# A change to a kernel

A Trainium2 kernel in raw Bass. Each change is traced through the code before it is run; then its result is given, and at the end why.

## The inputs

From the reference program:

~~~python
D_MODEL = 1024
BATCH = 1
SEQ = 256
DEPTH = 2
GRID_W = 64
CTX_LEN = 256
HEAD_DIM = 64
ROPE_THETA = 10000.0
NORM_EPS = 1e-6
NEG_INF = -1e30
SWA_HEADS = 8
SWA_KV_HEADS = 2
WINDOW = 128
BLOCK = 128
RWKV_HEADS = 8
RWKV_WIDTH = RWKV_HEADS * HEAD_DIM
DECAY_LORA = 64
AAA_LORA = 64
GATE_LORA = 128
RWKV_GN_EPS = 64e-5
DIFF_HEADS = 4
DIFF_V_DIM = 2 * HEAD_DIM
DIFF_SUBLN_EPS = 1e-5
N_BRANCHES = 3
D_FF = 2816
N_EXPERTS = 8
TOP_K = 2
D_FF_EXPERT = 3584
MOE_BLOCK = 128
N_DENSE = (DEPTH + 1) // 2
N_MOE = DEPTH // 2
SWA_Q = SWA_HEADS * HEAD_DIM
SWA_KV = SWA_KV_HEADS * HEAD_DIM
RWKV_SPLITS = (RWKV_WIDTH, RWKV_WIDTH, RWKV_WIDTH, DECAY_LORA, DECAY_LORA, AAA_LORA, AAA_LORA, GATE_LORA)
RWKV_COLS = 3 * RWKV_WIDTH + 2 * DECAY_LORA + 2 * AAA_LORA + GATE_LORA
DIFF_QK = DIFF_HEADS * 2 * HEAD_DIM
DIFF_V = DIFF_HEADS * DIFF_V_DIM
IN_SPLITS = (SWA_Q, SWA_KV, SWA_KV, RWKV_COLS, DIFF_QK, DIFF_QK, DIFF_V, N_BRANCHES * D_MODEL)
~~~

The reference program's inputs, by name, type and shape:

~~~text
x: float32 [1, 256, 1024]
c: float32 [1, 1024]
ctx: float32 [1, 256, 1024]
c_ctx: float32 [1024]
ada_w: float32 [2, 1024, 6144]
ada_b: float32 [2, 6144]
pre_mix_g: float32 [2, 1024]
post_mix_g: float32 [2, 1024]
pre_ffn_g: float32 [2, 1024]
post_ffn_g: float32 [2, 1024]
w_in: float32 [2, 1024, 7296]
swa_sink: float32 [2, 8]
rwkv_mu_prev: float32 [2, 1920]
rwkv_mu_next: float32 [2, 1920]
rwkv_w0: float32 [2, 2, 512]
rwkv_w_up: float32 [2, 2, 64, 512]
rwkv_a0: float32 [2, 2, 512]
rwkv_a_up: float32 [2, 2, 64, 512]
rwkv_g_up: float32 [2, 128, 512]
rwkv_k_k: float32 [2, 512]
rwkv_k_a: float32 [2, 512]
rwkv_r_k: float32 [2, 8, 64]
rwkv_lnx_g: float32 [2, 512]
rwkv_lnx_b: float32 [2, 512]
diff_lambda: float32 [2, 4, 64]
diff_subln_g: float32 [2, 128]
proj_swa: float32 [2, 512, 1024]
proj_rwkv: float32 [2, 512, 1024]
proj_diff: float32 [2, 512, 1024]
w_out: float32 [2, 1024, 1024]
ffn_w_gate: float32 [1, 1024, 2816]
ffn_w_up: float32 [1, 1024, 2816]
ffn_w_down: float32 [1, 2816, 1024]
router_w: float32 [1, 1024, 8]
moe_w_gate: float32 [1, 8, 1024, 3584]
moe_w_up: float32 [1, 8, 1024, 3584]
moe_w_down: float32 [1, 8, 3584, 1024]
~~~

## The kernel

This version passes the check below. Parts that the changes do not touch are left out, as marked.

~~~python
import math
from contextlib import ExitStack
import numpy as np
import concourse.bass as bass
from concourse import mybir
D = 1024
T = 512
SEQ = 256
KT = D // 128
HD = 64
CH = 64
NCH = T // CH
FF = 2816
FT = FF // 128
EF = 3584
# ... lines 16 to 50 left out
    eye = np.eye(128, dtype=f)
# ... lines 52 to 79 left out
class Ring:
    def __init__(self, banks, full, free):
        self.banks, self.full, self.free = banks, full, free
        self.made = self.taken = self.due = 0
        self.jobs = {}
        self.starts = {}
    def start(self, name):
        self.starts[name] = self.made
    def begin(self, name):
        self.taken = self.starts[name]
    def claim(self):
        self.due = max(0, self.made - len(self.banks) + 1)
        return self.banks[self.made % len(self.banks)]
    def done(self, name=None):
        self.made += 1
        self.jobs[name] = self.made
    def take(self):
        self.taken += 1
        return self.banks[(self.taken - 1) % len(self.banks)]
class Stream:
    def __init__(self, chunks, sems, slots):
# ... lines 101 to 103 left out
        total = [0] * len(sems)
# ... lines 105 to 109 left out
    def landed(self):
        return self.sems[self.arrived % len(self.sems)], self.in_count[self.arrived]
    def arrive(self):
        self.arrived += 1
        return self.slots[(self.arrived - 1) % len(self.slots)]
    def release(self, ring):
        self.released.append((ring.full, ring.made))
# ... lines 117 to 119 left out
    def __call__(self, sem, k=1):
        self.n[sem.name] = self.n.get(sem.name, 0) + k
        return self.n[sem.name]
def trunk(nc, io, out):
# ... lines 124 to 127 left out
    AX = mybir.AxisListType
    ctx = ExitStack()
    with ctx:
        def sb(name, shape, dt=f32):
            return ctx.enter_context(nc.sbuf_tensor(name, shape, dt))
        def sem(name):
            return ctx.enter_context(nc.semaphore(name))
        HT = sb("HT", [128, KT, T])
        AT = sb("AT", [128, KT, T])
        SLOTS, SLOT = 3, 4096
        WR = sb("WR", [128, SLOTS, SLOT])
        YA = sb("YA", [128, 4, T])
        YB = sb("YB", [128, 4, T])
        YC = sb("YC", [128, 4, T])
        tab = sb("tab", [128, TAB_W])
        vec = sb("vec", [128, 2 * VEC_L + 16])
        rep = sb("rep", [128, 2, 8 + 256])
# ... lines 145 to 148 left out
        cvec = sb("cvec", [128, 32])
        sink8, cv2 = cvec[:, 8:16], cvec[:, 16:20]
        RS = sb("RS", [128, 2, T])
        eS = sb("eS", [128, 4, 2, 8])
        st = eS[:, :, :, 0:4]
# ... lines 154 to 164 left out
        eye, perm, swap, blk, ones = tb("eye"), tb("perm"), tb("swap"), tb("blk"), tb("ones")
        masks = tb("masks").rearrange("p (m d c) -> p m d c", m=8, d=2)
        stacked = tb("stacked").rearrange("p (d c) -> p d c", d=2)
        def area(at, n, w=T):
            return ar[:, at:at + n * w].rearrange("p (n w) -> p n w", n=n)
# ... lines 170 to 183 left out
        CC = ar[:, TR0 + 8 * 512:TR0 + 8 * 512 + 8 * CW].rearrange("p (q w) -> p q w", q=8)
# ... lines 185 to 193 left out
        Qs, Qd = area(0, 4), area(2048, 4)
        Ks = area(4096, 2)
        Kd = area(5120, 4)
        Vt = area(7168, 4, 640)
        Pb = ar[:, 9728:9728 + 2048].rearrange("p (i c t) -> p i c t", i=2, c=2)
        PTb = area(11776, 2)
        late_rows = [PTb[:, i, :] for i in range(2)]
# ... lines 201 to 207 stand in the diff
                     [Kd[:, j, :] for j in range(4)]
        RES = area(0, KT)
        MG = HT
        MO = area(4096, KT)
        SQ = area(8192, KT)
        sgb = rtmp
        sgd8 = area(15872, KT)
        mtmp = ar[:, 19968:20480]
        hid = area(8192, FT)
        CAP, NB = 96, 3
        WIDE = (512, 384)
# ... lines 219 to 224 left out
        Ysb = area(17024, 2, 512)
        SQm = area(18048, KT, SEQ)
        rt = area(20096, 2, 64)
        FA = YB[:, :, :].rearrange("p j (i t) -> p (j i) t", i=2)
        Atok = YA[:, :, :].rearrange("p (b i) t -> p b (i t)", b=2)
        htmp = area(19456, 2)
        banks = [ctx.enter_context(nc.psum_tensor(f"bank{i}", [128, 512], f32))[:, :] for i in range(8)]
# ... lines 232 to 237 stand in the diff
        flag_ready = sem("flag_ready")
        dve_step2 = sem("dve_step2")
        used = [sem("expert_weights_used"), sem("overflow_weights_used")]
        w_in = [sem(f"weights_in_{i}") for i in range(SLOTS)]
        vectors_in, consts_in = sem("vectors_in"), sem("consts_in")
# ... lines 243 to 248 left out
        h_ready = sem("h_ready")
        sq_ready = sem("sq_ready")
        at_scaled = sem("at_scaled")
        at_ready = sem("at_ready")
        dve_step = sem("dve_step")
# ... lines 254 to 260 stand in the diff
        kk_read = sem("key_root_read")
        p_ready = sem("p_ready")
        m_ready = sem("m_ready")
        es_ready = sem("es_ready")
# ... lines 265 to 280 left out
        for l in range(2):
# ... lines 282 to 319 left out
            else:
                chunk(kxn(io["router_w"][0], slice(0, NE)))
                for e in range(NE):
                    for s_ in range(2):
                        cols = slice(0, 4 * WIDE[0]) if s_ == 0 else slice(4 * WIDE[0], EF)
# ... lines 325 to 332 left out
        W = Stream(chunks, w_in, [WR[:, i, :] for i in range(SLOTS)])
        last = [WR[:, (len(chunks) - i) % SLOTS, :] for i in (3, 2, 1)]
# ... lines 335 to 338 left out
        landed, arrive, release = W.landed, W.arrive, W.release
# ... lines 340 to 345 left out
        C0s = (0, SEQ)
        LAM = [0.8 - 0.6 * math.exp(-0.3 * l) for l in range(2)]
        hq = [(q, h) for q in range(8) for h in range(2)]
        def pair(x, q, h):
# ... lines 350 to 361 stand in the diff
        @block.tensor
        def _(pe):
            seen = Seen()
            pe.wait_ge(vectors_in, 16)
            def mm(o, lhsT, rhs, first, last):
                return pe.matmul(o, lhsT, rhs, start=first, stop=last)
            def ada_product(l, j):
                pe.wait_ge(*landed())
# ... lines 370 to 396 left out
            def squares_sum(l, n, c0, src, wait):
                bank = A.claim()
                pe.wait_ge(A.free, A.due)
                for k in range(n):
                    wait(k)
# ... lines 402 to 417 left out
            def recurrence_inputs(l):
# ... lines 419 to 447 left out
                for n in range(8):
# ... lines 449 to 453 left out
                    cols = slice(128 * j, 128 * j + 128)
# ... lines 455 to 475 left out
            def recurrence(l):
# ... lines 477 to 553 left out
                for i in range(NCH):
                    X, XT = Xs[i % 2], XTs[i % 2]
# ... lines 556 to 607 left out
            def recurrence_output(l):
                c0 = C0s[l]
                for what in ("mean", "var"):
                    for j in range(4):
                        pe.wait_ge(to_pe_v, seen(to_pe_v))
# ... lines 613 to 619 left out
            def rope(l, n):
                kind, at = (("qs", 0), ("ks", 4), ("qd", 5), ("kd", 9))[(n >= 4) + (n >= 5) + (n >= 9)]
                pe.wait_ge(A.free, A.jobs[((kind, l), n - at)])
# ... lines 623 to 627 left out
            def attention_inputs(l):
                c0 = C0s[l]
                w8 = lambda w, n: w[:, 0:KT * n].rearrange("p (k n) -> p k n", k=KT)
                pe.wait_ge(*landed())
# ... lines 632 to 635 left out
                pe.wait_ge(*landed())
# ... lines 637 to 649 left out
                pe.wait_ge(*landed())
# ... lines 651 to 654 left out
                pe.wait_ge(*landed())
# ... lines 656 to 660 left out
                pe.wait_ge(V_.free, V_.jobs[("rope", l, 4)])
# ... lines 662 to 665 left out
                pe.wait_ge(*landed())
                w = w8(arrive(), 512)
                for b in range(4):
# ... lines 669 to 673 left out
                    V_.done()
                    if b == 0:
                        rope(l, 8)
                        ada_turn(l, 8)
                    elif b < 3:
                        rope(l, 7 + 2 * b)
                        rope(l, 8 + 2 * b)
# ... lines 681 to 689 stand in the diff
                pe.wait_ge(A.free, A.due)
                for k in range(KT):
                    last = mm(bank[:, c0:T], w[:, k, 128 * (j % tiles):128 * (j % tiles) + 128], AT[:, k, c0:T],
                              k == 0, k == KT - 1)
                last.then_inc(A.full, 1)
                A.done(("gate", l, b, j))
            def merge_proj(l, b, j, w):
                c0 = C0s[l]
                bank = V_.claim()
                pe.wait_ge(V_.free, V_.due)
                for k in range(4):
                    last = mm(bank[:, c0:T], w[:, k, :], (YA, YB, YC)[b][:, k, c0:T], k == 0, k == 3)
                last.then_inc(V_.full, 1)
# ... lines 703 to 773 stand in the diff
                    if j % 4 == 0:
                        pe.wait_ge(*landed())
                        w = arrive().rearrange("p (k n) -> p k n", k=KT)
                    merge_gate(l, 2, j, w, 4)
                    if j % 4 == 3:
                        release(A)
                    if j < 4:
                        pe.wait_ge(to_pe_a, seen(to_pe_a))
                        bank = A.claim()
                        pe.wait_ge(A.free, A.due)
# ... lines 784 to 789 stand in the diff
                    merge_proj(l, 2, j, w[:, :, 128 * j:128 * j + 128])
                release(V_)
                pe.wait_ge(V_.free, V_.jobs[("merge", l, 2, KT - 1)])
                for j in range(2):
                    pe.wait_ge(*landed())
                    w = arrive().rearrange("p (k n) -> p k n", k=KT)
                    feature_major(w, 4, c0, A, ("wo", l, j), src=MG)
# ... lines 797 to 803 left out
            def norm(c0):
                squares_sum(0, KT, c0, AT, lambda k: pe.wait_ge(sq_ready, seen(sq_ready)))
            def ffn(l):
                for j in range(FT // 2):
                    pe.wait_ge(*landed())
# ... lines 809 to 827 left out
                for j in range(KT):
                    pe.wait_ge(*landed())
# ... lines 830 to 837 left out
                squares_sum(l, KT, 0, AT, lambda k: pe.wait_ge(A.free, A.jobs[("dn", l, k)]))
            def moe(l):
                pe.wait_ge(at_ready, seen(at_ready, KT))
                pe.wait_ge(*landed())
# ... lines 842 to 891 left out
            def experts(p, A, V_, S, W, used):
# ... lines 893 to 941 left out
                def beside(e, name, s_, c):
                    if (name, s_) == ("gate", 0) and e and c in (1, 2):
                        combine(e - 1, c - 1)
                    if (name, s_, c) == ("up", 0, 0) and e < NE - 1:
                        gather(e + 1)
                    if (name, s_, c) == ("up", 0, 1):
                        weights_turned(e)
                    if (name, s_) == ("gate", 1) and c in (1, 2):
                        hidden_turned(e, 2 * c - 2)
                        hidden_turned(e, 2 * c - 1)
                def hidden(e, name, s_, ring):
# ... lines 953 to 958 left out
                    for c in range(KT // 2):
                        pe.wait_ge(*W.landed())
# ... lines 961 to 975 left out
                def down(e, ring):
# ... lines 977 to 981 left out
                    for c in range(7):
                        pe.wait_ge(*W.landed())
# ... lines 984 to 1013 left out
                for e in range(NE):
                    gate, up = (A, V_) if e % 2 == 0 else (V_, A)
# ... lines 1016 to 1022 left out
            ada()
            for l in range(2):
                norm(0)
                recurrence_inputs(l)
                S.start(("steps", l))
# ... lines 1028 to 1034 stand in the diff
                (ffn if l == 0 else moe)(l)
        @block.scalar
        def _(act):
            seen = Seen()
            act.dma_start(vec[:, :], io["vectors"]).then_inc(vectors_in, 16)
            act.dma_start(tab[:, :], io["tables"]).then_inc(consts_in, 16)
            act.dma_start(rep[:, :, :], io["repeated"]).then_inc(consts_in, 16)
# ... lines 1042 to 1045 left out
            def a(ins, s, wait=False):
                own[s.name] = own.get(s.name, 0) + 1
                ins.then_inc(s, 1)
                if wait:
                    act.wait_ge(s, own[s.name])
            def f(out, in_, func, **k):
                return act.activation(out, in_, func, **k)
            def free(ins, name=None):
                ins.then_inc(A.free, 1)
                if name is not None:
                    marks[name] = A.taken
            a(f(silc[:, :, 0:2], vec[:, 2 * VEC_L:2 * VEC_L + 16].rearrange("p (k s) -> p k s", s=2), ACT.Silu), silc_ready)
            def ada_row(l, j):
                bank = A.take()
                act.wait_ge(A.full, A.taken)
                if j not in (0, 1, 4, 5, 6, 10, 11):
                    act.wait_ge(S.full, S.jobs[("turn", l, j - 2)])
# ... lines 1063 to 1067 left out
            def norm(l, c0, which):
# ... lines 1069 to 1076 left out
                for k in range(KT):
                    for s in range(c0 // SEQ, 2):
                        act.wait_ge(at_scaled, seen(at_scaled))
                        ins = f(AT[:, k, SEQ * s:SEQ * s + SEQ], AT[:, k, SEQ * s:SEQ * s + SEQ], ACT.Identity,
                                bias=mods[:, (0 if which == "mix" else 24) + k, s:s + 1])
# ... lines 1082 to 1126 left out
            def recurrence(l):
# ... lines 1128 to 1139 left out
                for i in range(NCH):
                    X, XT = Xs[i % 2], XTs[i % 2]
# ... lines 1142 to 1163 left out
            def attention_inputs(l):
                c0 = C0s[l]
                for n, (dst, c) in enumerate([(Qs[:, j, :], c0) for j in range(4)] + [(Ks[:, 0, :], 0)] +
                                             [(Qd[:, j, :], c0) for j in range(4)] +
                                             [(Kd[:, j, :], 0) for j in range(4)]):
                    bank = A.take()
                    act.wait_ge(A.full, A.taken)
                    free(f(dst[:, c:T], bank[:, c:T], ACT.Copy))
                    if n in (3, 4, 8):
                        ada_row(l, 5 + (3, 4, 8).index(n))
                bank = A.take()
                act.wait_ge(A.full, A.taken)
# ... lines 1176 to 1220 stand in the diff
                act.wait_ge(A.full, A.taken)
                free(f(out[:, c0:T], bank[:, c0:T], ACT.Sigmoid), ("sgb", l, b, j))
            def merge(l):
                c0 = C0s[l]
                for j in range(4):
# ... lines 1226 to 1276 left out
            def experts(p, A, V_, S):
# ... lines 1278 to 1280 left out
                for e in range(NE):
                    gate = (A, V_)[e % 2]
                    for s_ in range(2):
                        if e:
                            act.wait_ge(S.full, S.jobs[("hidden", p, e - 1, (3, 6)[s_])])
                        for t in range(NB):
                            bank = full(gate, ("gate", p, e, s_, t))
                            f(hidm[s_][:, t, :], bank[:, 0:WIDE[s_]], ACT.Silu).then_inc(gate.free, 1)
                    if e:
                        act.wait_ge(S.full, S.jobs[("combine", p, e - 1, 1, 1)])
                    for y in range(2):
                        bank = full(gate, ("y", p, e, y))
                        f(Ysb[:, y, :], bank[:, :], ACT.Copy).then_inc(gate.free, 1)
            for j in range(4):
                ada_row(0, j)
            for l in range(2):
                norm(l, 0, "mix")
                recurrence_inputs(l)
# ... lines 1299 to 1305 stand in the diff
                (ffn if l == 0 else moe)(l)
        @block.vector
        def _(dve):
            seen = Seen()
            own = {}
            chain = [dve_step]
            def v(ins, s=None, wait=True):
                s = s or chain[0]
                own[s.name] = own.get(s.name, 0) + 1
                ins.then_inc(s, 1)
                if wait:
                    dve.wait_ge(s, own[s.name])
            def vf(ins, wait=True):
                ins.then_inc(V_.free, 1)
                if wait:
                    dve.wait_ge(V_.free, V_.taken)
            TT, TS, STT = dve.tensor_tensor, dve.tensor_scalar, dve.scalar_tensor_tensor
# ... lines 1323 to 1329 left out
            def ada_turned(l, j):
                bank = S.take()
                dve.wait_ge(S.full, S.taken)
                TT(mods[:, 4 * j:4 * j + 4, :], bank[:, 0:8].rearrange("p (i s) -> p i s", s=2),
                   V(l, "ada_b")[:, 4 * j:4 * j + 4].unsqueeze(2).to_broadcast([128, 4, 2]), ALU.add).then_inc(S.free, 1)
            def coefficients(l, n):
                m, g, add = ((8, "pre_mix", 1.0), (16, "post_mix", 0.0), (32, "pre_ffn", 1.0), (40, "post_ffn", 0.0))[n]
# ... lines 1337 to 1339 left out
            def norm(l, c0, which):
                dve.wait_ge(A.free, marks[("root", l, which)])
                v(dve.reciprocal(RS[:, 1, c0:T], RS[:, 0, c0:T]))
                ci = 0 if which == "mix" else 2
                for k in range(KT):
                    for s in range(c0 // SEQ, 2):
                        c = slice(SEQ * s, SEQ * s + SEQ)
                        v(STT(AT[:, k, c], HT[:, k, c], coef[:, ci, k, s:s + 1], RS[:, 1, c], ALU.mult, ALU.mult),
                          at_scaled, wait=False)
            def recurrence_inputs(l):
# ... lines 1350 to 1355 left out
                v(dve.memset(thw[64:128, :], 0.0), wait=False)
                v(dve.memset(thw1[0:64, :], 0.0), wait=False)
                v(dve.memset(adin1[0:64, :], 0.0), wait=False)
                v(dve.memset(onesw, 1.0), wait=False)
                v(dve.memset(YA[:, :, :], 0.0), wait=False)
                for d in range(2):
                    v(dve.memset(Rc[:, d, :, :, 0 if d == 0 else CH], 0.0))
                def shifted(n):
# ... lines 1364 to 1370 left out
                    ins = STT(x2[:, :, 0:SEQ - 1], b2[:, :, 1:SEQ], V(l, "mu_n", n), x2[:, :, 0:SEQ - 1], ALU.mult,
# ... lines 1372 to 1378 left out
                def scans(n):
# ... lines 1380 to 1382 left out
                    for c in range(NCH):
# ... lines 1384 to 1388 left out
                        ins = dve.tensor_tensor_scan(o, onesw, i_, 0.0, ALU.mult, ALU.add)
# ... lines 1390 to 1451 left out
            def recurrence(l):
# ... lines 1453 to 1462 left out
                def begin_inverse(i):
                    X, XT, LT = Xs[i % 2], XTs[i % 2], LTs[i % 2]
# ... lines 1465 to 1499 left out
                for b in range(2):
                    for h in range(2):
                        rows = slice(64 * h, 64 * h + 64)
                        v(dve.tensor_copy(per_q(MV[rows, b, 2, :]), eye[rows, rows].unsqueeze(1).to_broadcast([64, 8, CH])),
                          wait=False)
# ... lines 1505 to 1542 left out
            def recurrence_output(l):
# ... lines 1544 to 1556 left out
                for j in range(4):
                    y = YA[:, j, c0:T]
                    dve.wait_ge(A.free, marks[("gnroot", l, j)])
# ... lines 1560 to 1564 left out
            def attention_inputs(l):
                bank = V_.take()
                dve.wait_ge(V_.full, V_.taken)
                vf(dve.tensor_copy(Vt[:, :, 0:128], bank[:, :].rearrange("p (b n) -> p b n", b=4)), wait=False)
                S.begin(("late", l))
                cs, sn = tb("cos"), tb("sin")
                def rope(n):
# ... lines 1572 to 1584 left out
                for b in range(4):
                    bank = V_.take()
                    dve.wait_ge(V_.full, V_.taken)
                    vf(dve.tensor_copy(Vt[:, b, 128:640], bank[:, :]), wait=False)
                    if b == 0:
                        rope(8)
                        ada_turned(l, 8)
                    elif b < 3:
                        rope(7 + 2 * b)
                        rope(8 + 2 * b)
# ... lines 1595 to 1604 stand in the diff
                    v(dve.tensor_reduce(cvec[:, 4 + i:5 + i], rtmp[:, 1, 0:64], AX.X, ALU.add))
                v(TS(sink8, rep[:, l, 0:8], HD ** 0.5, None, ALU.mult))
# ... lines 1607 to 1681 stand in the diff
                    dve.wait_ge(A.free, marks[("dfroot", l, j)])
                    v(dve.reciprocal(RS[:, 1, c0:T], RS[:, 0, c0:T]), to_act)
                    ins = STT(YC[:, j, c0:T], YC[:, j, c0:T], cvec[:, 7:8], RS[:, 1, c0:T], ALU.mult, ALU.mult)
                    v(ins, dve_step if j < 3 else to_pe_v)
                for j in range(KT):
                    merged(l, 2, j, sgd8[:, j, :])
# ... lines 1688 to 1693 left out
            def post(l, c0, which, src, old=HT):
                dve.wait_ge(A.free, marks[("postroot", l, which)])
# ... lines 1696 to 1703 left out
            def ffn(l):
                for n in range(FT):
                    dve.wait_ge(A.free, marks[("silu", l, n)])
                    bank = V_.take()
                    dve.wait_ge(V_.full, V_.taken)
                    vf(TT(hid[:, n, :], htmp[:, n % 2, :], bank[:, :], ALU.mult), wait=False)
# ... lines 1710 to 1715 left out
            def moe(l):
# ... lines 1717 to 1720 left out
                for b in range(2):
# ... lines 1722 to 1726 left out
                    dve.wait_ge(lam_out, seen(lam_out))
# ... lines 1728 to 1735 left out
                for b in range(2):
                    for k4 in range(2):
                        bank = V_.take()
                        dve.wait_ge(V_.full, V_.taken)
                        vf(dve.tensor_copy(Atok[:, b, 512 * k4:512 * k4 + 512], bank[:, :]), wait=False)
# ... lines 1741 to 1757 left out
            def experts(p, A, V_, S):
# ... lines 1759 to 1761 left out
                def select(e):
                    for b in range(2):
                        r = rt[:, b, :]
                        ins = TS(Psel[:, e % 2, b, :], tb("iota")[:, 0:CAP], r[:, 56 + e:57 + e], r[:, 48 + e:49 + e],
                                 ALU.is_equal, ALU.mult)
                        v(ins, chain[0] if b == 0 else to_pe_v, wait=False)
                def weigh(e):
                    for b in range(2):
                        r = rt[:, b, :]
                        for y, (n, c0, c1) in enumerate(((2, 0, 64), (4, 64, 96))):
                            ins = TS(Pw[:, b, 128 * y:128 * y + 128].rearrange("p (n c) -> p n c", n=n),
# ... lines 1773 to 1789 left out
                def multiplied(e, s_):
                    gate, up = (A, V_) if e % 2 == 0 else (V_, A)
# ... lines 1792 to 1887 left out
    cols = lambda x: np.asarray(x, f).reshape(-1, 128).T
# ... lines 1889 to 1896 left out
    rep = np.concatenate([np.asarray(inputs["swa_sink"], f), np.asarray(inputs["diff_lambda"], f).reshape(2, 256)], 1)
# ... lines 1898 to 1911 left out
~~~

## The check

Each version is built for the chip and then run in the instruction-level simulator with its race detector on. The run must end, and the outputs must be finite and agree with the reference within bounds. A version can fail by a data race, a semaphore race, a deadlock, NaN or inf, wrong values, a read of memory that it has not written, or a refusal by the build. The simulator fills memory that was never written with NaN and refuses most reads of bytes that still belong to an earlier tile.

## Change 1, to the kernel above

~~~diff
--- before.py
+++ after.py
@@ -201,7 +201,6 @@
         gap_rows = [ar[:, 12800 + 512 * i:13312 + 512 * i] for i in range(2)]
         rtmp = area(12800, 2)
         SQd = area(13824, 4)
-        Q1s, Q1d = area(15872, 4), area(17920, 4)
         def ada_rows(l, j):
             return input_rows if j == 4 else (early_rows if j < 4 else late_rows if j < 10 else gap_rows)[j % 2]
         rope_tiles = [Qs[:, j, :] for j in range(4)] + [Ks[:, 0, :]] + [Qd[:, j, :] for j in range(4)] + \
@@ -232,6 +231,11 @@
         A = Ring(banks[0:3], sem("a_full"), sem("a_free"))
         V_ = Ring(banks[3:6], sem("v_full"), sem("v_free"))
         S = Ring(banks[6:8], sem("s_full"), sem("s_free"))
+        SC = Ring([banks[0], banks[1], banks[2], banks[6]], sem("scores_full"), sem("scores_free"))
+        PT = Ring(banks[5:6], sem("turned_full"), sem("turned_free"))
+        PV = Ring([banks[4][:, 0:128], banks[4][:, 128:256]], sem("values_full"), sem("values_free"))
+        GA = Ring(banks[7:8], sem("gate_full"), sem("gate_free"))
+        PR = Ring(banks[3:4], sem("projection_full"), sem("projection_free"))
         A2 = Ring(banks[0:3], sem("a2_full"), sem("a2_free"))
         V2 = Ring(banks[3:6], sem("v2_full"), sem("v2_free"))
         S2 = Ring(banks[6:8], sem("s2_full"), sem("s2_free"))
@@ -254,7 +258,6 @@
         to_pe_a = sem("act_to_pe")
         to_pe_v = sem("vector_to_pe")
         to_act = sem("vector_to_act")
-        to_dve = sem("act_to_vector")
         lam_in, lam_out = sem("exponent_ready"), sem("exponential_ready")
         to_pool = sem("vector_to_pool")
         scanned = sem("decays_scanned")
@@ -350,12 +353,12 @@
             return x[64 * h:64 * h + 64, 64 * q:64 * q + 64]
         def items(l):
             qbs = range(2 if l else 0, 4)
-            return ([("s", u, qb) for u in range(8) for qb in qbs] + [("d", h, qb) for h in range(4) for qb in qbs])
-        MERGE_ORDER = [("gate", 0)] + [x for j in range(1, KT) for x in (("gate", j), ("proj", j - 1))] + [("proj", KT - 1)]
-        def merge_beside(l, n):
-            ns, nd = (32, 16) if l == 0 else (16, 8)
-            b, n, total = (1, n, ns) if n < ns else (0, n - ns, nd)
-            return [(what, b, j) for what, j in MERGE_ORDER[16 * n // total:16 * (n + 1) // total]]
+            return ([("s", u, qb) for u in range(4) for qb in qbs] + [("d", h, qb) for h in range(4) for qb in qbs])
+        def pieces(l):
+            return 3 if l == 0 else 6
+        def beside_units(l, n, k):
+            q = 2 * pieces(l)
+            return [(1 - x // (12 * KT), x // 12 % KT) for x in range(q * n, q * n + q) if x % 12 == k]
         marks = {}
         spill = nc.dram_tensor("residual_spill", (D, SEQ), f32, kind="Internal").ap()
         block = ctx.enter_context(nc.Block())
@@ -681,9 +684,6 @@
                 release(V_)
                 ada_product(l, 9)
                 ada_turn(l, 9)
-                pe.wait_ge(V_.free, V_.jobs[("rope", l, 12)])
-                pe.wait_ge(A.free, A.jobs[("k2", l)])
-                pe.wait_ge(to_pe_v, seen(to_pe_v))
             def merge_gate(l, b, j, w, tiles):
                 c0 = C0s[l]
                 bank = A.claim()
@@ -703,71 +703,99 @@
                 V_.done(("merge", l, b, j))
             def attention(l):
                 its = items(l)
+                c0 = C0s[l]
                 held = {}
-                def beside(n):
-                    for what, b, j in merge_beside(l, n):
-                        if what == "gate":
-                            if j % 2 == 0:
-                                pe.wait_ge(*landed())
-                                held[b, j // 2] = arrive()
-                            merge_gate(l, b, j, held[b, j // 2][:, 0:KT * 256].rearrange("p (k n) -> p k n", k=KT), 2)
+                def beside(i):
+                    for x in range(pieces(l) * i, pieces(l) * (i + 1)):
+                        b, j, k = 1 - x // (12 * KT), x // 12 % KT, x % 12
+                        if k == 0 and j % 2 == 0:
+                            pe.wait_ge(*landed())
+                            held[0] = arrive()
+                        cols = slice(128 * (j % 2), 128 * (j % 2) + 128)
+                        if k < KT:
+                            w = held[0][:, 0:KT * 256].rearrange("p (k n) -> p k n", k=KT)
+                            bank = GA.claim()
+                            if k == 0:
+                                pe.wait_ge(GA.free, GA.due)
+                            last = mm(bank[:, c0:T], w[:, k, cols], AT[:, k, c0:T], k == 0, k == KT - 1)
+                            if k == KT - 1:
+                                last.then_inc(GA.full, 1)
+                                GA.done(("gate", l, b, j))
                         else:
-                            if b == 0 and j == 0:
-                                pe.wait_ge(V_.free, V_.jobs[("pv", l, 8 * (4 if l == 0 else 2) - 1)])
-                            w = held[b, j // 2][:, KT * 256:KT * 256 + 4 * 256].rearrange("p (k n) -> p k n", k=4)
-                            merge_proj(l, b, j, w[:, :, 128 * (j % 2):128 * (j % 2) + 128])
-                            if j % 2:
-                                release(V_)
+                            k -= KT
+                            w = held[0][:, KT * 256:KT * 256 + 4 * 256].rearrange("p (k n) -> p k n", k=4)
+                            bank = PR.claim()
+                            if k == 0:
+                                pe.wait_ge(PR.free, PR.due)
+                                if b == 0 and j == 0:
+                                    pe.wait_ge(PV.free, PV.jobs[("pv", l, len(its) // 2 - 1)])
+                            last = mm(bank[:, c0:T], w[:, k, cols], (YA, YB)[b][:, k, c0:T], k == 0, k == 3)
+                            if k == 3:
+                                last.then_inc(PR.full, 1)
+                                PR.done(("merge", l, b, j))
+                                if j % 2:
+                                    release(PR)
                 def scores(n):
                     kind, u, qb = its[n]
                     nk = SEQ if qb < 2 else T
                     qc = slice(128 * qb, 128 * qb + 128)
-                    for c in range(1 if kind == "s" else 2):
-                        h = u % 2 if kind == "s" else c
-                        q = (Qs, Q1s)[h][:, u // 2, qc] if kind == "s" else (Qd, Q1d)[h][:, u, qc]
-                        k = Ks[:, 0 if u // 4 == h else 1, 0:nk] if kind == "s" else Kd[:, u, 0:nk]
-                        bank = S.claim()
-                        pe.wait_ge(S.free, S.due)
+                    for c in range(2):
+                        r = slice(64 * c, 64 * c + 64)
+                        q = (Qs if kind == "s" else Qd)[r, u, qc]
+                        k = Ks[r, 0 if u // 2 == c else 1, 0:nk] if kind == "s" else Kd[r, u, 0:nk]
+                        bank = SC.claim()
+                        pe.wait_ge(SC.free, SC.due)
                         last = mm(bank[:, 0:nk], q, k, True, True)
-                        last.then_inc(S.full, 1)
-                        S.done(("sc", l, n, c))
-                def turn(n):
+                        last.then_inc(SC.full, 1)
+                        SC.done(("sc", l, n, c))
+                def turn(n, c):
                     kind, u, qb = its[n]
                     pe.wait_ge(p_ready, seen(p_ready))
-                    bank = A.claim()
-                    pe.wait_ge(A.free, A.due)
+                    bank = PT.claim()
+                    pe.wait_ge(PT.free, PT.due)
                     for b in range(2 if qb < 2 else 4):
-                        last = pe.transpose(bank[:, 128 * b:128 * b + 128], Pb[:, n % 2, 0, 128 * b:128 * b + 128], eye)
-                    last.then_inc(A.full, 1)
-                    A.done(("pt", l, n))
+                        last = pe.transpose(bank[:, 128 * b:128 * b + 128], Pb[:, n % 2, c, 128 * b:128 * b + 128], eye)
+                    last.then_inc(PT.full, 1)
+                    PT.done(("pt", l, n))
                 def values(n):
                     kind, u, qb = its[n]
-                    pe.wait_ge(A.free, A.jobs[("pt", l, n)])
-                    bank = V_.claim()
-                    pe.wait_ge(V_.free, V_.due)
+                    pe.wait_ge(PT.free, PT.jobs[("pt", l, n)])
+                    bank = PV.claim()
+                    pe.wait_ge(PV.free, PV.due)
                     nb = 2 if qb < 2 else 4
                     for b in range(nb):
                         if kind == "s":
-                            h, g = u % 2, u // 4
-                            last = mm(bank[64 * h:64 * h + 64, 0:128], Vt[:, b, 64 * g:64 * g + 64],
-                                      PTb[:, n % 2, 128 * b:128 * b + 128], b == 0, b == nb - 1)
+                            g = u // 2
+                            for c in range(2):
+                                last = mm(bank[64 * c:64 * c + 64, :], Vt[:, b, 64 * g:64 * g + 64],
+                                          PTb[:, c, 128 * b:128 * b + 128], b == 0, b == nb - 1)
                         else:
-                            last = mm(bank[:, 0:128], Vt[:, b, 128 + 128 * u:256 + 128 * u],
-                                      PTb[:, n % 2, 128 * b:128 * b + 128], b == 0, b == nb - 1)
-                    last.then_inc(V_.full, 1)
-                    V_.done(("pv", l, n))
+                            last = mm(bank, Vt[:, b, 128 + 128 * u:256 + 128 * u],
+                                      PTb[:, 0, 128 * b:128 * b + 128], b == 0, b == nb - 1)
+                    last.then_inc(PV.full, 1)
+                    PV.done(("pv", l, n))
+                pe.wait_ge(A.free, A.made)
+                pe.wait_ge(S.free, S.made)
                 scores(0)
-                for n in range(len(its) + 2):
-                    if n + 1 < len(its) and its[n + 1][0] == "s":
+                pe.wait_ge(V_.free, V_.made)
+                for n in range(len(its) + 1):
+                    if n + 1 < len(its):
                         scores(n + 1)
-                    if 1 <= n <= len(its):
-                        turn(n - 1)
-                    if n + 1 < len(its) and its[n + 1][0] == "d":
-                        scores(n + 1)
-                    if n >= 2:
-                        values(n - 2)
+                    if n >= 1:
+                        turn(n - 1, 0)
                     if n < len(its):
-                        beside(n)
+                        beside(2 * n)
+                    if n >= 1 and its[n - 1][0] == "s":
+                        turn(n - 1, 1)
+                    early = l == 1 and n == len(its) // 2
+                    if early:
+                        values(n - 1)
+                    if n < len(its):
+                        beside(2 * n + 1)
+                    if n >= 1 and not early:
+                        values(n - 1)
+                pe.wait_ge(SC.free, SC.made)
+                pe.wait_ge(GA.free, GA.made)
             def merge(l):
                 c0 = C0s[l]
                 for j in range(KT):
@@ -784,6 +812,8 @@
                         mm(bank[:, c0:T], ones, SQd[:, j, c0:T], True, True).then_inc(A.full, 1)
                         A.done(("dfsum", l, j))
                 pe.wait_ge(to_pe_v, seen(to_pe_v))
+                pe.wait_ge(PV.free, PV.made)
+                pe.wait_ge(PR.free, PR.made)
                 pe.wait_ge(*landed())
                 w = arrive().rearrange("p (k n) -> p k n", k=4)
                 for j in range(KT):
@@ -1028,7 +1058,6 @@
                 recurrence(l)
                 recurrence_output(l)
                 attention_inputs(l)
-                S.start(("scores", l))
                 attention(l)
                 merge(l)
                 norm(C0s[l])
@@ -1176,45 +1205,43 @@
                 free(f(Ks[:, 1, :], bank[:, :], ACT.Copy))
                 ada_row(l, 8)
                 ada_row(l, 9)
-                for q0, q1, n in ((Qs, Q1s, 3), (Qd, Q1d, 8)):
-                    act.wait_ge(V_.free, V_.jobs[("rope", l, n)])
-                    a(f(q1[64:128, :, c0:T], q0[64:128, :, c0:T], ACT.Copy), to_dve)
                 act.wait_ge(lam_in, seen(lam_in))
                 a(f(cvec[:, 4:6], cvec[:, 4:6], ACT.Exp), lam_out)
             def attention(l):
                 its = items(l)
+                c0 = C0s[l]
                 for n in range(len(its) + 1):
                     if n < len(its):
                         kind, u, qb = its[n]
                         nk = SEQ if qb < 2 else T
-                        for c in range(1 if kind == "s" else 2):
-                            bank = S.take()
-                            act.wait_ge(S.full, S.taken)
-                            act.wait_ge(m_ready, seen(m_ready))
-                            if n >= 2:
-                                act.wait_ge(A.full, A.jobs[("pt", l, n - 2)])
+                        act.wait_ge(m_ready, seen(m_ready))
+                        if n >= 2:
+                            act.wait_ge(PT.full, PT.jobs[("pt", l, n - 2)])
+                        for c in range(2):
+                            bank = SC.take()
+                            act.wait_ge(SC.full, SC.taken)
                             f(Pb[:, n % 2, c, 0:nk], bank[:, 0:nk], ACT.Exp, scale=HD ** -0.5,
-                              bias=st[:, n % 4, c, 1:2], accum_out=st[:, n % 4, c, 2:3]).then_inc(S.free, 1)
-                            marks[("exp", l, n, c)] = S.taken
+                              bias=st[:, n % 4, c, 1:2], accum_out=st[:, n % 4, c, 2:3]).then_inc(SC.free, 1)
+                            marks[("exp", l, n, c)] = SC.taken
                         if kind == "s":
-                            a(f(st[:, n % 4, 0, 3:4], st[:, n % 4, 0, 1:2], ACT.Exp, bias=rep[:, l, u:u + 1]),
-                              es_ready)
+                            a(f(st[:, n % 4, :, 3:4], st[:, n % 4, :, 3:4], ACT.Exp), es_ready)
                     if n >= 1:
                         kind, u, qb = its[n - 1]
                         nk = SEQ if qb < 2 else T
-                        bank = A.take()
-                        act.wait_ge(A.full, A.taken)
-                        if n >= 3:
-                            act.wait_ge(V_.full, V_.jobs[("pv", l, n - 3)])
-                        free(f(PTb[:, (n - 1) % 2, 0:nk], bank[:, 0:nk], ACT.Copy))
+                        if n >= 2:
+                            act.wait_ge(PV.full, PV.jobs[("pv", l, n - 2)])
+                        for c in range(2 if kind == "s" else 1):
+                            bank = PT.take()
+                            act.wait_ge(PT.full, PT.taken)
+                            f(PTb[:, c, 0:nk], bank[:, 0:nk], ACT.Copy).then_inc(PT.free, 1)
                     if n < len(its):
-                        for what, b, j in merge_beside(l, n):
-                            if what == "gate":
-                                if j >= 2:
-                                    act.wait_ge(V_.free, V_.jobs[("merge", l, b, j - 2)])
-                                elif b == 0:
-                                    act.wait_ge(V_.free, V_.jobs[("merge", l, 1, KT - 2 + j)])
-                                gate(l, b, j, sgb[:, j % 2, :])
+                        for b, j in beside_units(l, n, KT - 1):
+                            bank = GA.take()
+                            act.wait_ge(GA.full, GA.taken)
+                            if b == 0 or j >= 2:
+                                act.wait_ge(PR.free, PR.jobs[("merge", l, b if j >= 2 else 1, (j - 2) % KT)])
+                            f(sgb[:, j % 2, c0:T], bank[:, c0:T], ACT.Sigmoid).then_inc(GA.free, 1)
+                            marks[("sgb", l, b, j)] = GA.taken
             def gate(l, b, j, out):
                 c0 = C0s[l]
                 bank = A.take()
@@ -1299,7 +1326,6 @@
                 recurrence(l)
                 recurrence_output(l)
                 attention_inputs(l)
-                S.begin(("scores", l))
                 attention(l)
                 merge(l)
                 norm(l, C0s[l], "ffn")
@@ -1595,10 +1621,6 @@
                 ada_turned(l, 9)
                 for n in (1, 2):
                     coefficients(l, n)
-                for q0, q1, s in ((Qs, Q1s, dve_step), (Qd, Q1d, to_pe_v)):
-                    v(dve.memset(q1[0:64, :, C0s[l]:T], 0.0), wait=False)
-                    dve.wait_ge(to_dve, seen(to_dve))
-                    v(dve.memset(q0[64:128, :, C0s[l]:T], 0.0), s)
                 lv = rep[:, l, 8:264].rearrange("p (i n) -> p i n", i=4)
                 for i in range(2):
                     v(TT(rtmp[:, 1, 0:64], lv[:, 2 * i, :], lv[:, 2 * i + 1, :], ALU.mult))
@@ -1607,75 +1629,81 @@
                 v(TS(cvec[:, 7:8], V(l, "subln", 0), 1.0 - LAM[l], None, ALU.mult), lam_in)
             def attention(l):
                 its = items(l)
-                dve.wait_ge(lam_out, seen(lam_out))
-                v(STT(cvec[:, 6:7], cvec[:, 4:5], LAM[l], cvec[:, 5:6], ALU.add, ALU.subtract))
+                c0 = C0s[l]
                 def maxima(n):
                     kind, u, qb = its[n]
                     nk = SEQ if qb < 2 else T
-                    for c in range(1 if kind == "s" else 2):
-                        dve.wait_ge(S.full, S.jobs[("sc", l, n, c)])
-                        bank = S.banks[(S.jobs[("sc", l, n, c)] - 1) % 2]
+                    m, bias, e = (st[:, n % 4, :, i:i + 1] for i in (0, 1, 3))
+                    for c in range(2):
+                        dve.wait_ge(SC.full, SC.jobs[("sc", l, n, c)])
+                        bank = SC.banks[(SC.jobs[("sc", l, n, c)] - 1) % 4]
                         if kind == "s" and qb >= 2:
                             k0 = 384 if qb == 2 else 256
                             w = slice(k0, k0 + 128)
                             b0 = 0 if qb == 2 else 128
                             v(TT(bank[:, w], bank[:, w], tb("band")[:, b0:b0 + 128], ALU.add))
-                        m = st[:, n % 4, c, 0:1]
-                        v(dve.tensor_reduce(m, bank[:, 0:nk], AX.X, ALU.max))
-                        if kind == "s":
-                            v(TT(m, m, sink8[:, u:u + 1], ALU.max))
-                        v(TS(st[:, n % 4, c, 1:2], m, -(HD ** -0.5), None, ALU.mult), m_ready)
+                        v(dve.tensor_reduce(st[:, n % 4, c, 0:1], bank[:, 0:nk], AX.X, ALU.max), wait=c > 0)
+                    if kind == "s":
+                        v(TT(m, m, sink8[:, 2 * u:2 * u + 2].unsqueeze(2), ALU.max))
+                        v(TS(bias, m, -(HD ** -0.5), None, ALU.mult))
+                        v(TT(e, bias, rep[:, l, 2 * u:2 * u + 2].unsqueeze(2), ALU.add), m_ready)
+                    else:
+                        v(TS(bias, m, -(HD ** -0.5), None, ALU.mult), m_ready)
                 def normalise(n):
                     kind, u, qb = its[n]
                     nk = SEQ if qb < 2 else T
+                    total, r = st[:, n % 4, :, 2:3], st[:, n % 4, :, 3:4]
                     s0, s1 = st[:, n % 4, 0, :], st[:, n % 4, 1, :]
                     p0, p1 = Pb[:, n % 2, 0, 0:nk], Pb[:, n % 2, 1, 0:nk]
-                    dve.wait_ge(S.free, marks[("exp", l, n, 0 if kind == "s" else 1)])
+                    dve.wait_ge(SC.free, marks[("exp", l, n, 1)])
                     if kind == "s":
                         dve.wait_ge(es_ready, seen(es_ready))
-                        v(TT(s0[:, 2:3], s0[:, 2:3], s0[:, 3:4], ALU.add))
-                        v(dve.reciprocal(s0[:, 3:4], s0[:, 2:3]))
-                        v(TS(p0, p0, s0[:, 3:4], None, ALU.mult), p_ready)
+                        v(TT(total, total, r, ALU.add))
+                        v(dve.reciprocal(r, total))
+                        v(TS(p0, p0, s0[:, 3:4], None, ALU.mult), p_ready, wait=False)
+                        v(TS(p1, p1, s1[:, 3:4], None, ALU.mult), p_ready)
                     else:
-                        v(dve.reciprocal(s0[:, 3:4], s0[:, 2:3]), wait=False)
-                        v(dve.reciprocal(s1[:, 3:4], s1[:, 2:3]))
+                        v(dve.reciprocal(r, total))
                         v(TS(p1, p1, s1[:, 3:4], cvec[:, 6:7], ALU.mult, ALU.mult))
                         v(STT(p0, p0, s0[:, 3:4], p1, ALU.mult, ALU.subtract), p_ready)
                 def empty(n):
                     kind, u, qb = its[n]
-                    bank = V_.take()
-                    dve.wait_ge(V_.full, V_.taken)
+                    bank = PV.take()
+                    dve.wait_ge(PV.full, PV.taken)
                     qc = slice(128 * qb, 128 * qb + 128)
-                    if kind == "s":
-                        h = u % 2
-                        ins = dve.tensor_copy(YA[64 * h:64 * h + 64, u // 2, qc], bank[64 * h:64 * h + 64, 0:128])
-                    else:
-                        ins = dve.tensor_copy(YC[:, u, qc], bank[:, 0:128])
-                    vf(ins, wait=False)
-                for n in range(len(its) + 3):
+                    dve.tensor_copy((YA if kind == "s" else YC)[:, u, qc], bank).then_inc(PV.free, 1)
+                for n in range(len(its) + 2):
+                    if n == len(its) // 2:
+                        dve.wait_ge(lam_out, seen(lam_out))
+                        v(STT(cvec[:, 6:7], cvec[:, 4:5], LAM[l], cvec[:, 5:6], ALU.add, ALU.subtract))
                     if n < len(its):
                         maxima(n)
                     if 1 <= n <= len(its):
                         normalise(n - 1)
-                    if n >= 3:
-                        empty(n - 3)
+                    if n >= 2:
+                        empty(n - 2)
                     if 1 <= n <= len(its):
-                        for what, b, j in merge_beside(l, n - 1):
-                            if what == "proj":
-                                merged(l, b, j, sgb[:, j % 2, :])
+                        for b, j in beside_units(l, n - 1, 11):
+                            bank = PR.take()
+                            dve.wait_ge(GA.free, marks[("sgb", l, b, j)])
+                            dve.wait_ge(PR.full, PR.taken)
+                            if b == 1:
+                                TT(MG[:, j, c0:T], sgb[:, j % 2, c0:T], bank[:, c0:T], ALU.mult).then_inc(PR.free, 1)
+                            else:
+                                v(TT(mtmp[:, c0:T], sgb[:, j % 2, c0:T], bank[:, c0:T], ALU.mult))
+                                TT(MG[:, j, c0:T], MG[:, j, c0:T], mtmp[:, c0:T], ALU.add).then_inc(PR.free, 1)
+                                dve.wait_ge(PR.free, PR.taken)
             def merged(l, b, j, g):
                 c0 = C0s[l]
                 dve.wait_ge(A.free, marks[("sgb", l, b, j)])
                 bank = V_.take()
                 dve.wait_ge(V_.full, V_.taken)
-                if b == 1:
-                    vf(TT(MG[:, j, c0:T], g[:, c0:T], bank[:, c0:T], ALU.mult))
-                else:
-                    v(TT(mtmp[:, c0:T], g[:, c0:T], bank[:, c0:T], ALU.mult))
-                    vf(TT(MG[:, j, c0:T], MG[:, j, c0:T], mtmp[:, c0:T], ALU.add))
+                v(TT(mtmp[:, c0:T], g[:, c0:T], bank[:, c0:T], ALU.mult))
+                vf(TT(MG[:, j, c0:T], MG[:, j, c0:T], mtmp[:, c0:T], ALU.add))
             def merge(l):
                 c0 = C0s[l]
-                dve.wait_ge(V_.free, V_.taken)
+                dve.wait_ge(PV.free, PV.taken)
+                dve.wait_ge(PR.free, PR.taken)
                 v(dve.memset(cvec[:, 3:4], 0.0), to_act)
                 v(dve.memset(cvec[:, 3:4], 0.0), to_pool)
                 for j in range(4):
~~~

### Trace

1. Diff, in order.
 - Q1s/Q1d are removed (columns 15872 to 19968).
 - New rings: SC on banks 0,1,2,6; PT on bank 5; PV on the two 128-column parts of bank 4; GA on bank 7; PR on bank 3. Ten semaphores are added.
 - to_dve is removed. items() has 4 "s" units of two heads; beside work is cut into 192 pieces.
 - PE: three waits are removed before attention, its body is rewritten, and merge gains PV and PR waits.
 - ACT: the Q copies go and attention is rewritten. S.start and S.begin for "scores" go.
 - DVE: the memsets go; lambda moves to mid-attention; maxima, normalise, empty and merged change.

2. Are the heads still matched? Old head u used tile u//2, half u%2, and `Ks[:, 0 if u//4 == h else 1]`. New head is 2u+c, so its group is (2u+c)//4 = u//2 and its key index is `0 if u // 2 == c else 1`. Both operands take rows 64c to 64c+63, the only rows that were nonzero before. Values use g = u//2 and write partitions 64c onward. Sink columns `2 * u:2 * u + 2` unsqueezed are [128,2,1], matching `st[:, n % 4, :, 3:4]`. bias+sink, then Exp, equals the old expression. The mapping holds.

3. Are Q and K ready for scores(0), which precedes `pe.wait_ge(V_.free, V_.made)`? It reads Qs tile 0, Ks tile 0 and Ks tile 1. PE already waited V_.jobs[("rope", l, 4)] in attention_inputs, and `A.free, A.made` covers the Ks[:,1] copy. Later tiles follow V_.made, which includes rope 12. The removed to_pe_v wait and its increment are one each per layer, so counts stay level.

4. Bank handover in. A.made and S.made cover banks 0-2, 6 and 7; V_.made covers 3-5 before the first turn, values or projection. Handover out: SC.free and GA.free are waited at the end; PT was waited by the last values; PV and PR are waited in merge before merge_proj uses V_. S.taken after "late" now equals what PE made, since no scores job enters S. Left-out lines of merge and the gap rows are not judged.

5. Scores ring. scores(n+1) claims two banks and needs exp(n-1). At n=1 made is 4, dues 1 and 2: the exps of item 0. ACT loop 0 produces them without needing anything from PE loop 1. m_ready rises once per item and is waited once. The c=0 reduction is not waited, but the c=1 reduction's wait has a count covering both, before m is read. In the d branch the single TS serves both columns.

6. Turning. For s, p_ready rises twice (p0, p1) and turn(n,0), turn(n,1) wait once each; for d once and once. `PT.jobs[("pt", l, n)]` is overwritten by the c=1 turn, so ACT's n-2 wait before rewriting Pb covers both halves. ACT rewrites PTb for n-1 only after PV.full of n-2. PT has one bank, so turn(n-1,1) waits copy c=0; ACT reaches it after exp(n), whose scores were issued in PE loop n-1. No cycle.

7. Pieces. Layer 0: 6 per item × 32 = 192 = 2·8·12. Layer 1: 12 × 16 = 192. GA: for layer 0 unit 0, k=7 is x=7, item 1; unit 1 starts at x=12, beside(4) in loop 2. Its wait needs ACT's loop-1 sigmoid, reached after copies of item 0, both turned in PE loop 1. PR in layer 1: unit g at k=8 sits in beside(2g+1) and waits merge of g-1, in DVE loop g after empty(g-2), whose values ran in PE loop g-1. This clears.

8. Does the YA wait deadlock? Layer 1, unit 8: x=96..107, k=8 is x=104 in beside(17). It needs the empty of item 7. `early` at n=8 puts values(7) first. The empty is in DVE loop 9, after maxima(9) (scores(9) issued at the start of loop 8) and normalise(8), and before merging unit 8. It closes. Layer 0: x=104 is in beside(34), loop 17; values(15) ran in loop 16, and DVE loop 17 empties it. The last trip has no beside; DVE's loop len+1 empties the last item.

9. sgb reuse: ACT waits PR.free for j-2, or (1,6), (1,7) at the start of b=0. The b=1 MG write is no longer waited by DVE itself. Is its b=0 read stale? The read follows a wait on ACT's sigmoid, which followed PR.free for (1,6) or (1,7), at or past the count of the MG write for that j. mtmp has its own wait, and the `PR.free, PR.taken` wait guards reuse. ACT first writes sgb (rtmp) after lam_in, later than DVE's rtmp work.

10. Lambda: cvec[:,6] is formed at n=16 (layer 0) or 8 (layer 1); the first d normalise is one trip later. YC and YA copies raise PV.free, and DVE's merge waits it. Weight chunks: arrive on k=0 of even j, release on k=3 of odd j with PR.full, in the old order; the gate products precede that matmul.

11. Bank 4. values(n) waits only PV.free of count made-1, so the empty of n-1 may be outstanding while PE writes the other part. The Trainium skill's PSUM page says different columns of one bank and quadrant still collide between engines. Is it ordered otherwise? DVE emits p_ready for n, then turns to empty(n-1), a 128-column copy of what values(n-1) wrote in the preceding PE loop. PE must first turn item n, ACT must copy it, then values(n) starts. No semaphore names that order, but a [128,128] copy ends well before those transposes and the ACT copy. The bytes are disjoint. The hazard is real in principle; overlap in the run is unlikely.

12. Accumulation bits: start on one part of bank 4 clears bits of the other, whose group is already complete. The two s groups open together lie in different quadrants, which the skill's PSUM page calls independent. GA and PR groups stay open across other work, but own their banks. Row-tile scores at 0 and 64 go to different banks.

13. Weighing: values, counts and ordering close. The riskiest access is values(n) in bank 4 beside the DVE copy of the other part. Its bytes are ordered by `pe.wait_ge(PV.free, PV.due)`, while the bank as a whole is, for most items of layer 0, kept apart only by the chain through p_ready and PT.free in time. A pass is forecast, with a bank conflict as the main alternative.

Verdict before the run: it passes the check (chance of passing: 71 in 100).

### Result

The version failed with a data race.

~~~text
PsumBankConflict: PSUM bank conflict (core 0): PE WRITE(bank4) and the earlier DVE READ(bank4) both use PSUM bank 4, partitions 0-31, and nothing orders them: the earlier instruction is DVE instruction #616 and engine PE is only synchronized with DVE instructions through #615.
Prior Instruction I-30536 : DVE TensorCopy wait:S[values_full]>=1 out=[dt.float32@YA_set:[[2048, 128], [1, 128]]] in=[dt.float32@bank4_set:[[512, 128], [1, 128]]]  update:S[values_free]++1
Current Instruction I-4207 :  PE Matmult wait:S[values_free]>=0 out=[dt.float32@bank4_set+128:[[512, 64], [1, 128]]] in=[dt.float32@ar_set+11776:[[21064, 128], [1, 128]], dt.float32@ar_set+7168:[[21064, 128], [1, 64]]] start_tensor_calc=True stop_tensor_calc=False tile_size=(128, 64) tile_position=(0, 0) 
~~~

## Trying a fix

Step 11 found this: `values(1)` writes `bank4_set+128` after `values_free>=0` while DVE #616, `empty(0)` after `values_full>=1`, may still read bank 4; PE knows DVE only through #615. A repair must count every earlier copy, hence `PV.made`; no spare bank is left.

~~~diff
--- before.py
+++ after.py
@@ -762,5 +762,5 @@
                     pe.wait_ge(PT.free, PT.jobs[("pt", l, n)])
                     bank = PV.claim()
-                    pe.wait_ge(PV.free, PV.due)
+                    pe.wait_ge(PV.free, PV.made)
                     nb = 2 if qb < 2 else 4
                     for b in range(nb):
~~~

`values(n)` now waits for `empty(n - 1)`, which DVE reaches in trip n+1 after `maxima(n + 1)` and `normalise(n)`. Scores n+1 are issued in PE trip n, and `values(n - 1)` precedes them on that chain, so no cycle appears. The early `values(7)` needs `empty(6)` in DVE trip 8, before anything from `beside(17)`. No count changes. The remaining risk is a second fault further on, such as one in left-out lines reached after attention. Chance of passing: 80 in 100.

The patched version passed the check.

The run confirms that waiting on `PV.made` cures the fault without a deadlock; the patched version was not run on a chip. It gives up the overlap of `values(n)` with `empty(n - 1)`. "must count every earlier copy" is too strong: `empty(n - 2)` placed before `normalise(n - 1)` should let `p_ready` order it, since PE waits for that count before it turns item n-1; that variant was not run. "`values(n - 1)` precedes them" is false: PE trip n issues `scores(n + 1)` first.

## Why change 1 failed

Two different engines need a semaphore order on one bank and quadrant, whichever columns they touch; the Trainium skill's PSUM page gives that rule. Before the change each slot of `V_` was a whole bank.

On a chip, the PSUM page gives an error and mostly wrong read data if the two overlap. Whether they would overlap was not run: item 1's turn and ACT's copy stand between `p_ready` and values(1), a delay but no order.

The trace in hindsight. Step 11 had the missing edge, then closed it with "a [128,128] copy ends well before those transposes and the ACT copy". That is elapsed time, whereas the check runs a race detector, which asks for an order. Step 13's "values, counts and ordering close" is false for this pair; it repeated the timing argument and ranked the conflict as only an alternative.

Step 2 says both operands take "the only rows that were nonzero before". That is true of the queries alone: the old code zeroed half of each query tile and read all rows of the keys. The mapping still holds, since the zeroed query rows contributed nothing.

To carry over. When a change makes two ring slots out of parts of one PSUM bank that share a quadrant, compute the wait before each slot is written and look for a semaphore path from the other engine's last access to the other slot; disjoint columns and elapsed time do not order the bank.
